# A change to a kernel

A Trainium2 kernel in raw Bass. Each change is traced through the code before it is run; then its result is given, and at the end why.

## The inputs

From the reference program:

~~~python
D_MODEL = 1024
BATCH = 1
SEQ = 256
DEPTH = 2
MIX_WIDTH = D_MODEL
MLA_HEADS = 8
MLA_V = (MIX_WIDTH // 2) // MLA_HEADS
MLA_NOPE = 64
MLA_ROPE = 32
MLA_Q_LORA = D_MODEL // 4
MLA_KV_LORA = D_MODEL // 8
FOX_HEADS = 8
FOX_HEAD_DIM = (MIX_WIDTH // 2) // FOX_HEADS
FOX_W = FOX_HEADS * FOX_HEAD_DIM
IN_SPLITS = (MLA_Q_LORA, MLA_KV_LORA, MLA_ROPE, FOX_W, FOX_W, FOX_W, FOX_HEADS)
IN_COLS = sum(IN_SPLITS)
Q_BLOCK = 128
ROPE_THETA = 10000.0
D_FF = D_MODEL * 7 // 2
N_EXPERTS = 8
TOP_K = 2
EPS = 1e-6
DEPTH_2 = 1
HEAD_DIM = 64
RWKV_HEADS = 8
RWKV_DIM = RWKV_HEADS * HEAD_DIM
LORA_W = 64
LORA_A = 64
LORA_G = 128
RWKV_COLS = 3 * RWKV_DIM + LORA_W + LORA_A + LORA_G
ATTN_PATTERNS = ((128, 1), (512, 4), (2048, 16))
ATTN_HEADS_PER_GROUP = 4
ATTN_HEADS = ATTN_HEADS_PER_GROUP * len(ATTN_PATTERNS)
ATTN_DIM = ATTN_HEADS * HEAD_DIM
ATTN_COLS = 3 * ATTN_DIM
ATTN_OUT_DIM = ATTN_HEADS_PER_GROUP * HEAD_DIM
ROT_DIM = HEAD_DIM // 4
ROPE_THETA_2 = 500000.0
def setup_inputs(seed=0):
    out = dict(first_inputs(seed))
    for name, value in second_inputs(seed + 1).items():
        if name != "x":
            out[name + "_2"] = value
    return out
def setup_inputs(seed=0):
    import zlib
    import numpy as np
    out = dict(_drawn_inputs(seed))
    spreads = {}
    factors = {'q_norm_g': 3.171,
     'norm1_g_2': 2.999,
     'a_gate0_2': 2.722,
     'gn_w_2': 25.458,
     'gn_b_2': 22.396,
     'q_norm_g_2': 6.99,
     'k_norm_g_2': 8.0,
     'b_merge_2': 6.474,
     'b_router_group_2': 33.715,
     'b_router_expert_2': 38.968,
     'norm2_g_2': 7.449}
    for name, (base, spread) in spreads.items():
        noise = np.random.default_rng([zlib.crc32(name.encode()), seed]).standard_normal(out[name].shape)
        drawn = base * np.exp(spread * noise) if base else spread * noise
        out[name] = jnp.asarray(drawn.astype(out[name].dtype))
    for name, factor in factors.items():
        out[name] = (out[name] * factor).astype(out[name].dtype)
    return out
~~~

## The kernel

This version passes the check below. Parts that the changes do not touch are left out, as marked.

~~~python
import itertools
from contextlib import ExitStack, nullcontext
import numpy as np
import concourse.bass as bass
from concourse import mybir
ALU = mybir.AluOpType
ACT = mybir.ActivationFunctionType
F32 = mybir.dt.float32
I32 = mybir.dt.int32
AX = mybir.AxisListType.X
P = 128
D = 1024
DT = D // P
T = 256
TT = T // P
# ... lines 16 to 23 left out
def vector_columns():
# ... lines 25 to 31 left out
    at, out = 0, {}
    for name, n in cols:
        out[name] = slice(at, at + n)
        at += n
# ... lines 36 to 42 stand in the diff
        at += n
    return out, at
STRICT, INCL, UNIT, RESET = slice(768, 832), slice(832, 896), slice(896, 960), slice(960, 1216)
# ... lines 46 to 54 left out
TAB, NTAB = table_columns()
# ... lines 56 to 58 left out
    def up(self, k=1):
        self.count += k
        return self.sem, k
    def at(self, n):
        return self.sem, n + self.base
    def last(self):
        return self.sem, self.base + self.count
# ... lines 66 to 90 left out
    def load(self, sp, j, turn=0):
        p = self.order[j % self.slots]
        at = turn * self.n + (self.first + j)
# ... lines 94 to 111 left out
class Pieces:
# ... lines 113 to 118 left out
    def place(self, j):
        at = self.starts[j % len(self.starts)]
# ... lines 121 to 129 left out
    def load(self, sp, j, turn=0):
# ... lines 131 to 141 left out
        at = (self.turned + turn) * (16 * self.per) + 16 * (j // len(self.arrived) + 1)
# ... lines 143 to 146 left out
SHARED = {"turned_ready": "flip_out",
          "logits_done": "chain_done", "logits_out": "mid_out",
          "final_ready": "chain_done", "final_used": "mid_out", "rounds_over": "exp_done",
          "squares_added": "row_done", "o_squared": "rot_done", "fin_arrived": "ada_arrived", "y_final": "xg_ready",
          "lat_ready": "hidden_ready", "lat_root": "kk_step", "mixed_ready": "hidden_ready", "lora_done": "chain_done", "lora_out": "mid_out", "inputs_ready": "max_ready",
          "g_done": "z_done", "g_out": "z_out", "keys_ready": "kk_step", "key_squares": "state_out",
          "key_sums": "state_done", "key_roots": "inv_out", "prepared": "forget_step", "bonus_ready": "row_out",
          "bonus_sums": "mask_done", "bonus_out": "mask_out", "rot_out": "turn_out", "outer_ready": "act_step",
          "lora_arrived": "ada_arrived", "tab2_arrived": "x_arrived", "router_arrived": "ada_arrived"}
class Core:
    def __init__(self, nc, ctx, dram):
        self.nc, self.dram = nc, dram
        self.counters, self.family = {}, ""
        self.ctx = ctx
        sb = self.persistent
# ... lines 162 to 186 left out
    def counter(self, name):
        name = self.family + SHARED.get(name, name)
        if name not in self.counters:
            self.counters[name] = Counter(self.ctx.enter_context(self.nc.semaphore(name)))
        return self.counters[name]
# ... lines 192 to 199 left out
    def t(self, name):
        return self.tab[:, TAB[name]]
def spread(ap, n):
    return ap.unsqueeze(1).broadcast_to([ap.shape[0], n, ap.shape[1]])
# ... lines 204 to 206 left out
    def link(ins):
        ins.then_inc(*sig.up())
        eng.wait_ge(*sig.last())
# ... lines 210 to 212 left out
    for _ in range(n):
        k.nc.tensor.matmul(bank[:, 0:P], ident, ident, start=True, stop=True)
def dve_modulation(k, dve, loads, slots, l, c_row, product, link, first=0):
# ... lines 216 to 226 left out
ADA_FIRST, ADA_LATE = 8, 12
# ... lines 228 to 234 left out
def stage_setup(k, loads, nxt, side):
    nc = k.nc
    small = k.counter("small_arrived")
    act_step = k.counter("act_step")
    x_arrived = k.counter("x_arrived")
    c_row, product = (k.hT[:, i:i + 4, :].rearrange("p t n -> p (t n)") for i in (0, 4))
    norm = StreamNorm(k, k.bank[0])
    with nc.Block() as block:
        @block.sync
        def _(sp):
            sp.dma_start(c_row, k.dram["c_row"].partition_broadcast(P)).then_inc(*small.up(16))
            sp.dma_start(k.vec[:, :], k.dram["vec"][:, :]).then_inc(*small.up(16))
            for j in range(4):
                loads.load(sp, j)
            sp.dma_start(k.tab[:, :], k.dram["tab"][:, :]).then_inc(*x_arrived.up(16))
            sp.dma_start(k.xT[:, :, :], k.dram["xT"][:, :, :]).then_inc(*x_arrived.up(16))
            for j in range(4, loads.n):
                loads.load(sp, j)
            sp.dma_start(k.router["router1"], k.dram["router1"][:, :, :]).then_inc(*k.counter("router_arrived").up(16))
            nxt.load(sp, 0)
            nxt.load(sp, 1)
            side.head(sp)
        @block.scalar
        def _(act):
            act.wait_ge(*small.at(32))
            nc.scalar.activation(c_row, c_row, ACT.Silu).then_inc(*act_step.up())
            act.wait_ge(*x_arrived.at(32))
            for t in range(DT):
                norm.act_square(act, t, k.xT[:, t, :])
            act.wait_ge(*norm.square_used.at(DT))
            norm.act_root(act)
        @block.tensor
        def _(pe):
            pe.wait_ge(*x_arrived.at(32))
            for t in range(DT):
                norm.pe_sum(pe, t, norm.bank, t == 0, t == DT - 1)
            keep_warm(k, k.bank[7], 32)
        @block.vector
        def _(dve):
            link = linker(dve, k.counter("dve_step"))
            dve.wait_ge(*act_step.at(1))
            dve_modulation(k, dve, loads, range(6), 0, c_row, product, link)
            norm.dve_inverse(dve, link)
            dve_modulation(k, dve, loads, range(6, ADA_FIRST), 0, c_row, product, link)
            dve_bias(k, 0, slice(0, 2 * ADA_FIRST), link)
            dve_amp(k, 0, 0, link)
# ... lines 281 to 287 left out
        at = 0
        for src, n, _ in self.groups:
# ... lines 290 to 292 left out
        k, at = self.k, 0
        for g, (_, n, _) in enumerate(self.groups):
# ... lines 295 to 300 left out
    def dve_var(self, dve, eps=EPS):
        k = self.k
        for g, (_, _, width) in enumerate(self.groups):
# ... lines 304 to 346 left out
    def act_root(self, act, width=D):
# ... lines 348 to 361 left out
class TokenNorm(StreamNorm):
    def pe_sums(self, pe):
        rstd, last = self.k.rstd, 1 + (DT - 1) % 2
# ... lines 365 to 377 left out
    def pe_router(self, pe, weights, bank, tiles, ready):
        R = weights.shape[2]
# ... lines 380 to 388 left out
    S = k.counter
# ... lines 390 to 392 left out
        def sb(name, shape, dt=F32):
            return ctx.enter_context(nc.sbuf_tensor(f"{name}{l}", shape, dt))
# ... lines 395 to 418 left out
        rot_done, rope_ready = S("rot_done"), S("rope_ready")
        forget_step, forget_moved = S("forget_step"), S("forget_moved")
# ... lines 421 to 443 left out
            def _(pool):
                nc.gpsimd.memset(qf[64:96, :, :], 0.0)
                nc.gpsimd.memset(kf[64:96, :, :], 0.0).then_inc(*S("pool_step").up())
                pool.wait_ge(*S("pool_step").at(1))
                nc.gpsimd.memset(qf[96:97, :, :], 1.0)
                nc.gpsimd.memset(kf[64:65, :, :], 1.0).then_inc(*S("pool_step").up())
# ... lines 450 to 621 left out
            def _(sp):
                nxt.head(sp)
# ... lines 624 to 643 left out
            def _(act):
                act.wait_ge(*S("var_ready").at(1))
                nc.scalar.activation(inverse, inverse, ACT.Sqrt).then_inc(*S("lat_root").up())
                for n in range(DT):
                    act.wait_ge(*S("x_out").at(n + 1))
                    nxt_norm.act_own_square(act, n, k.xT[:, n, :])
            @block.vector
            def _(dve):
                v = nc.vector
                link = linker(dve, dve_step)
                dve.wait_ge(*S("sums_ready").at(1))
                link(v.tensor_scalar(inverse, group_sums, 1.0 / 512, EPS, ALU.mult, ALU.add))
                v.reciprocal(inverse, inverse).then_inc(*S("var_ready").up())
                dve.wait_ge(*S("lat_root").at(1))
                for n in range(DT):
                    dve.wait_ge(*(S("tile_done").at(n // 2 + 1) if n % 2 == 0 else loads.done(10 + n // 2)))
                    part, share = parts[n % 2], k.mod[:, l, 16 + n:17 + n]
                    v.tensor_tensor(part, out_banks[n % 4], inverse, ALU.mult).then_inc(*S("tile_out").up())
                    dve.wait_ge(*S("tile_out").last())
                    link(v.scalar_tensor_tensor(k.xT[:, n, :], part[:, 0, :], share, k.xT[:, n, :], ALU.mult, ALU.add))
                    v.scalar_tensor_tensor(k.xT[:, n, :], part[:, 1, :], share, k.xT[:, n, :], ALU.mult, ALU.add)\
                        .then_inc(*S("x_out").up())
                    if 1 <= n < DT - 1:
                        nxt_norm.dve_add(dve, n)
# ... lines 668 to 675 left out
    for part in parts:
# ... lines 677 to 681 left out
def causal_attention(k, kinds, prob, pT, sums, gains, sq, oT):
    nc = k.nc
    S = k.counter
# ... lines 685 to 694 left out
    with nc.Block() as block:
        @block.tensor
        def _(pe):
            def scores(u):
                kind, qb, h0 = units[u]
                q, kk, _, rows = kinds[kind]
# ... lines 701 to 719 left out
            def values(u):
                kind, qb, h0 = units[u]
# ... lines 722 to 745 left out
        def _(act):
# ... lines 747 to 766 left out
            def squares(u):
                kind, qb, h0 = units[u]
# ... lines 769 to 783 left out
        def _(dve):
# ... lines 785 to 791 left out
                    link(v.tensor_tensor(diagonal, diagonal, spread(k.t("causal"), 2), ALU.add))
# ... lines 793 to 801 left out
            def values_out(u):
                kind, qb, h0 = units[u]
# ... lines 804 to 820 left out
def stage_dense(k, l, loads, nxt, norm, nxt_norm):
    nc = k.nc
    S = k.counter
# ... lines 824 to 826 left out
    with ExitStack() as ctx:
        def sb(name, shape):
            return ctx.enter_context(nc.sbuf_tensor(name, shape, F32))
# ... lines 830 to 835 stand in the diff
        own = 24 - ADA_FIRST - ADA_LATE
        side = Loads(side_ring, own + 24, 3)
        with nc.Block() as block:
            @block.sync
            def _(sp):
# ... lines 841 to 852 stand in the diff
                norm.act_shift(act, k.hT, k.mod[:, l, 24:32])
                act.wait_ge(*S("small_arrived").at(16))
                nc.scalar.activation(c_row[:, :], c_row[:, :], ACT.Silu).then_inc(*S("act_step").up())
                for c in range(FFN_CHUNKS):
                    act.wait_ge(*loads.done(where["gate", c]))
                    if c >= 2:
                        act.wait_ge(*hidden_ready.at(c - 1))
                    nc.scalar.activation(silu[:, c % 2, :, :], k.bank[4 + c % 2][:, :].rearrange(
                        "p (t n) -> p t n", t=2), ACT.Silu).then_inc(*silu_done.up())
                nc.scalar.activation(k.rstd[:, 0, 0:1], k.t("eps"), ACT.Sqrt)
                for t in range(DT):
                    act.wait_ge(*S("x_out").at(t + 1))
                    nxt_norm.act_own_square(act, t, k.xT[:, t, :])
            @block.tensor
            def _(pe):
                keep_warm(k, k.bank[7], 8)
                for j, (kind, c) in enumerate(pairs):
# ... lines 870 to 887 left out
                    if c >= 2:
                        pe.wait_ge(*(silu_done if kind == "gate" else hidden_ready).at(c - 1))
# ... lines 890 to 931 left out
def stage_route(k, m, norm_gain, shift, norm, loads=None):
    nc = k.nc
    S = k.counter
    E, W, R = m.experts, m.width, m.router_cols
    dve_step, pe_step, act_step = S("dve_step"), S("pe_step"), S("act_step")
    small = m.small
# ... lines 938 to 943 left out
    with nc.Block() as block:
        @block.sync
        def _(sp):
            if loads is not None:
                for j in range(ISSUED, loads.slots):
                    loads.load(sp, j)
        @block.scalar
        def _(act):
            norm.act_root(act)
            if shift is not None:
                norm.act_shift(act, k.hT, shift)
            for n in range(4):
                tok, q = n // 2, n % 2
                act.wait_ge(*S("turn_done").at(n + 1))
                nc.scalar.activation(m.h_tok[:, tok, q * 512:(q + 1) * 512], turn_banks[n][:, :], ACT.Copy)
            act.wait_ge(*S("logit_step").at(1))
            nc.scalar.activation(col("w"), col("w"), ACT.Exp).then_inc(*S("exp_done").up())
            if m.grouped:
                act.wait_ge(*S("logit_step").at(2))
                nc.scalar.activation(col("gl"), col("gl"), ACT.Exp).then_inc(*S("exp_done").up())
# ... lines 964 to 994 left out
        def _(dve):
# ... lines 996 to 1003 left out
            iota = spread(k.t("iota")[:, 0:E], TT)
            L = col("l", E)
            def first_max(src, n, top, hot, rest):
                link(v.tensor_reduce(top, src, AX, ALU.max))
                link(v.tensor_tensor(hot, src, top.broadcast_to([P, TT, n]), ALU.is_equal))
                idx = col("idx", n)
                link(v.tensor_scalar(idx, hot, -1e6, 1e6, ALU.mult, ALU.add))
                link(v.tensor_tensor(idx, idx, iota[:, :, 0:n], ALU.add))
                link(v.tensor_reduce(col("at"), idx, AX, ALU.min))
                link(v.tensor_tensor(hot, iota[:, :, 0:n], col("at").broadcast_to([P, TT, n]), ALU.is_equal))
# ... lines 1014 to 1024 left out
                    link(v.tensor_tensor(small["hot1"][:, tok, 0:E].rearrange("p (g e) -> p g e", g=G),
                                         spread_last(small["ghot"][:, tok, :], per),
                                         spread_last(small["ghot"][:, tok, :], per), ALU.mult))
                link(v.tensor_tensor(L, L, col("hot1", E), ALU.mult))
                link(v.tensor_scalar(col("hot1", E), col("hot1", E), -NEG, NEG, ALU.mult, ALU.add))
                link(v.tensor_tensor(L, L, col("hot1", E), ALU.add))
# ... lines 1031 to 1037 left out
                v.tensor_scalar(col("at"), col("m1"), 0.0, None, ALU.mult).then_inc(*S("logit_step").up())
            v.tensor_tensor(m.chosen[:, :, :], col("hot1", E), col("hot2", E), ALU.add).then_inc(*S("mask_ready").up())
# ... lines 1040 to 1048 left out
def first_max(k, m, link, src, n, top, hot, rest):
    v, small = k.nc.vector, m.small
    iota, idx, at = spread(k.t("iota")[:, 0:n], TT), small["idx"][:, :, 0:n], small["at"][:, :, :]
# ... lines 1052 to 1059 left out
class TokenRoute:
    def __init__(self, k, m, norm):
        S = k.counter
        self.k, self.m, self.norm = k, m, norm
        self.logits_out, self.logits_turned, self.inverse_ready = S("logits_out"), S("logits_turned"), S("inverse_ready")
        self.tok_turned, self.tok_ready = S("tok_turned"), S("tok_ready")
        self.logit_step, self.exp_done, self.chosen_ready = S("logit_step"), S("exp_done"), S("chosen_ready")
        self.counts_done, self.totals_done, self.fullest_ready = S("counts_done"), S("totals_done"), S("fullest_ready")
        self.turn_banks = [k.bank[i] for i in (2, 3, 6, 7)]
        self.rows = k.rstd[0:m.router_cols, 1, :]
# ... lines 1070 to 1083 left out
    def pe(self, pe):
        k, m, nc = self.k, self.m, self.k.nc
        E, R = m.experts, m.router_cols
# ... lines 1087 to 1101 left out
        nc.tensor.matmul(k.bank[4][:, E:2 * E], k.t("ones"), m.chosen[:, 0, :], start=False, stop=True,
                         skip_group_check=True).then_inc(*self.counts_done.up())
# ... lines 1104 to 1106 left out
        mm.then_inc(*self.totals_done.up())
        pe.wait_ge(*self.tok_ready.at(4))
        pe.wait_ge(*k.counter("picks_ready").at(1))
    def dve(self, dve, link):
        k, m, v = self.k, self.m, self.k.nc.vector
        E, R, G, bias = m.experts, m.router_cols, 4, self.k.router_b
        v.tensor_copy(self.rows, k.bank[1][0:R, 0:T]).then_inc(*self.logits_out.up())
        dve.wait_ge(*self.norm.root_ready.at(1))
        v.reciprocal(m.inverse[:, :], m.inverse[:, :]).then_inc(*self.inverse_ready.up())
        dve.wait_ge(*self.inverse_ready.at(1))
        dve.wait_ge(*self.logits_turned.at(1))
        col = {name: x[:, :, :] for name, x in m.small.items()}
        gl, L, hot1, hot2 = col["gl"], col["l"], col["hot1"], col["hot2"]
# ... lines 1120 to 1126 left out
        for tok in range(TT):
            own = spread_last(m.small["ghot"][:, tok, :], E // G)
            link(v.tensor_tensor(m.small["hot1"][:, tok, :].rearrange("p (g e) -> p g e", g=G), own, own, ALU.mult))
# ... lines 1130 to 1134 left out
        v.tensor_tensor(m.chosen[:, :, :], hot1, hot2, ALU.add).then_inc(*self.chosen_ready.up())
        v.tensor_tensor(col["w"], col["m2"], col["m1"], ALU.subtract).then_inc(*self.logit_step.up())
        dve.wait_ge(*self.logit_step.at(1))
        v.tensor_scalar(col["at"], col["m1"], 0.0, None, ALU.mult).then_inc(*self.logit_step.up())
        dve.wait_ge(*self.chosen_ready.at(1))
        dve.wait_ge(*self.counts_done.at(1))
# ... lines 1141 to 1143 left out
        dve.wait_ge(*self.totals_done.at(1))
# ... lines 1145 to 1149 left out
def gate_weights(k, m, link):
    v, E = k.nc.vector, m.experts
    small = m.small
    w, w1, hot1, hot2 = small["w"][:, :, :], small["w1"][:, :, :], small["hot1"][:, :, :], small["hot2"][:, :, :]
# ... lines 1154 to 1162 left out
def pick_slots(k, m, experts, link):
    W, n = m.width, experts.stop - experts.start
    for t in range(TT):
        own = m.pick[:, t, experts.start * W:experts.stop * W].rearrange("p (e w) -> p e w", e=n)
        last = k.nc.vector.tensor_tensor(own, spread(k.t("iota")[:, 1:W + 1], n), spread_last(m.place[:, t, experts], W),
                                         ALU.is_equal)
        if t < TT - 1 or experts.start:
            link(last)
        else:
            last.then_inc(*k.counter("picks_ready").up())
def pick_rest(k, m, first, link):
    pick_slots(k, m, slice(first, m.experts), link)
    k.nc.vector.memset(m.pick[:, :, m.experts * m.width:m.experts * m.width + P], 0.0)\
        .then_inc(*k.counter("picks_ready").up())
# ... lines 1177 to 1204 left out
def next_round(k, m, link):
    for t in range(TT):
        link(k.nc.vector.tensor_scalar(m.place[:, t, :], m.place[:, t, :], -float(m.width), None, ALU.add))
# ... lines 1208 to 1213 stand in the diff
def rounds_of(k, family, works, per_round, ahead):
    k.family = family
    for i, work in enumerate(works):
        for name, n in per_round.items():
            c = k.counter(name)
# ... lines 1219 to 1231 stand in the diff
        self.sum_bank = (bank[6][:, 0:T], bank[6][:, T:2 * T], bank[7][:, 0:T])
        self.gather_bank, self.spread_bank = (bank[3], bank[4]), (bank[5], bank[4])
        self.gate_banks = bank[6:8]
        self.span = (WIDE, NARROW)
        self.tiles = (WIDE // TILE, NARROW // TILE)
        self.blocks = m.width // TILE
    def pe_gather(self, pe, g, half):
        m, W = self.m, self.m.width
# ... lines 1240 to 1246 stand in the diff
        mm.then_inc(*self.picked.up())
    def pe_spread(self, pe, g):
        m, W = self.m, self.m.width
# ... lines 1250 to 1258 left out
    def pe_project(self, pe, g, first, banks, width, depth=range(DT)):
        for t in depth:
            w = self.loads.ready(pe, first + t, g).rearrange("p (i n) -> p i n", i=QUADS)
# ... lines 1262 to 1268 stand in the diff
        w = self.loads.ready(pe, j, g).rearrange("p (f n) -> p f n", f=2)
        for f2 in range(2):
            n = 2 * (j - 32) + f2
            for r in range(self.blocks):
# ... lines 1273 to 1279 left out
    def pe_expert(self, pe, g, gates, last):
        k, m, looped = self.k, self.m, self.looped
        pe.wait_ge(*self.xg_ready.at(g * 2 + 2))
# ... lines 1283 to 1297 left out
        self.pe_project(pe, g, 24, self.up_bank, NARROW)
        pe.wait_ge(*self.turned_ready.at(g * 6 + 3))
# ... lines 1300 to 1308 stand in the diff
            self.pe_down(pe, g, j)
        if looped:
            self.pe_spread(pe, g)
    def act_expert(self, act, g, gates):
# ... lines 1313 to 1328 left out
    def dve_sums_out(self, dve, g, y_ready):
        dve.wait_ge(*self.loads.done(45, g))
        for r, q in itertools.product(range(self.blocks), (0, 1)):
            last = self.k.nc.vector.tensor_copy(self.m.y[r * TILE:(r + 1) * TILE, q * T:(q + 1) * T],
                                                self.sum_bank[r][q * TILE:(q + 1) * TILE, :])
# ... lines 1334 to 1342 stand in the diff
            dve.wait_ge(*self.spread_done.at(g * 4 + (q + 1)))
            self.k.nc.vector.tensor_tensor(acc[:, 2 * q:2 * q + 2, :],
                                           self.spread_bank[q % 2][:, :].rearrange("p (t n) -> p t n", t=2),
                                           acc[:, 2 * q:2 * q + 2, :], ALU.add).then_inc(*self.acc_done.up())
    def dve_expert(self, dve, g, last):
        v, m = self.k.nc.vector, self.m
        for c in range(2):
            dve.wait_ge(*self.loads.done(15 + 16 * c, g))
            dve.wait_ge(*self.turned_ready.at(g * 6 + 3 * c))
# ... lines 1352 to 1355 left out
            for r in range(self.blocks):
                dve.wait_ge(*self.hidden_ready.at(g * 6 + (3 * c + r + 1)))
# ... lines 1358 to 1366 stand in the diff
    W, G = m.width, m.experts
    main = BlockWork(k, m, loads, False)
    k.family = family
    more = [BlockWork(k, m, part, True) for part in again]
# ... lines 1371 to 1386 left out
    with nc.Block() as block:
        @block.sync
# ... lines 1389 to 1394 stand in the diff
                sp.wait_ge(*loads.done(45, G - 1))
                for work in rounds():
                    for j in range(work.loads.n):
                        work.loads.load(sp, j)
                    with sp.Fori(1, G) as g:
# ... lines 1400 to 1405 stand in the diff
                main.pe_gather(pe, 0, half)
# ... lines 1407 to 1409 left out
            with pe.If(fullest > W):
# ... lines 1411 to 1418 left out
                for work in rounds():
# ... lines 1420 to 1422 left out
                    pe.wait_ge(*k.counter("picks_ready").at(2))
# ... lines 1424 to 1467 left out
        def _(dve):
            v = nc.vector
# ... lines 1470 to 1477 stand in the diff
            def add_gated(link):
                for t in range(DT):
# ... lines 1480 to 1536 left out
class LaneWork:
    def __init__(self, k, m, loads, looped):
        S = k.counter
        self.looped = looped
# ... lines 1541 to 1543 left out
        self.picked, self.xg_ready = S("picked"), S("xg_ready")
# ... lines 1545 to 1549 left out
        self.gather_bank, self.spread_bank = (bank[5], bank[6]), (bank[4], bank[7])
# ... lines 1551 to 1553 left out
    def at(self, j, g):
        return (j, g) if self.looped else (g * self.per_group + j, 0)
# ... lines 1556 to 1565 left out
    def pe_group(self, pe, g, gates=False, last=False):
        k, m, loads, W = self.k, self.m, self.loads, self.m.width
        pe.wait_ge(*self.xg_ready.at(g * 2 + 1))
        for j in range(self.up_end):
            if 2 * j == self.per_proj:
                pe.wait_ge(*self.xg_ready.at(g * 2 + 2))
# ... lines 1572 to 1574 left out
            for i in range(self.depth):
                t = self.depth * (j % self.per_proj) + i
                for e in range(self.lanes):
                    own = slice(e * W, (e + 1) * W)
# ... lines 1579 to 1581 left out
        if gates:
            gate_turns(k, m, pe, 1, self.gate_banks)
            pe.wait_ge(*k.counter("picks_ready").at(2))
# ... lines 1585 to 1596 left out
        for j in range(2 * self.per_half):
            w = loads.ready(pe, *self.at(self.up_end + j, g)).rearrange("p (t e f) -> p t e f", t=self.depth, e=self.lanes)
            half = j // self.per_half
            for i in range(self.depth):
                f = self.depth * (j % self.per_half) + i
                for e in range(self.lanes):
                    own = slice(e * W, (e + 1) * W)
# ... lines 1604 to 1629 left out
    def dve_group(self, dve, g, last=False):
# ... lines 1631 to 1642 left out
        for half in range(2):
# ... lines 1644 to 1653 left out
def stage_lanes(k, m, loads, again, family, out, route):
    nc = k.nc
    S = k.counter
    W = m.width
    main = LaneWork(k, m, loads, False)
    G = m.experts // main.lanes
# ... lines 1660 to 1676 left out
        def _(sp):
            for j in range(ISSUED, loads.slots):
                loads.load(sp, j)
            loads.rest(sp)
            fullest = route.fullest(sp)
            with sp.If(fullest > W):
                sp.wait_ge(*loads.done(loads.n - 1))
                for work in rounds():
                    work.loads.head(sp)
                    work.loads.rest(sp)
                    with sp.Fori(1, G) as g:
                        for j in range(work.loads.n):
                            work.loads.load(sp, j, g)
            for q in range(4):
                sp.wait_ge(*S("x_out").at(q + 1))
                sp.dma_start(out[:, 2 * q:2 * q + 2, :], k.xT[:, 2 * q:2 * q + 2, :]).then_inc(*S("out").up(16))
            sp.wait_ge(*S("out").at(64))
# ... lines 1694 to 1732 left out
        def _(act):
            route.act(act)
            for g in range(G):
                main.act_group(act, g)
                if g == 0:
                    for t in range(TT):
                        gate_out(k, m, act, t, main.gate_banks)
            fullest = route.fullest(act)
            with act.If(fullest > W):
                for work in rounds():
                    for t in range(TT):
                        gate_out(k, m, act, t, work.gate_banks)
                    with act.Fori(0, G) as g:
                        work.act_group(act, g)
# ... lines 1747 to 1804 left out
class Mixture:
    def __init__(self, k, ctx, name, experts, width, router_name, router_cols, grouped, h_tok=None):
        self.name = name
        self.experts, self.width = experts, width
        self.router_name, self.router_cols, self.grouped = router_name, router_cols, grouped
        self.block = width if P % width else P
        def sb(n, shape, dt=F32):
            return ctx.enter_context(k.nc.sbuf_tensor(f"{name}_{n}", shape, dt))
        E = experts
        self.chosen, self.gates, self.place = (sb(n, [P, TT, E]) for n in ("chosen", "gates", "place"))
# ... lines 1815 to 1817 left out
        self.small = {n: sb(n, [P, TT, E]) for n in ("l", "l2", "hot1", "hot2", "idx")}
# ... lines 1819 to 1822 left out
        self.h_tok = sb("h_tok", [P, TT, D]) if h_tok is None else h_tok
        self.acc = sb("acc", [P, DT, T])
        if self.block == P:
            shared = sb("shared", [P, 2 * D])
            self.xg = shared[:, 0:D].rearrange("p (t n) -> p t n", t=DT)
            self.y = shared[:, D:2 * D]
            self.silu, self.hidden = sb("silu", [P, 512]), sb("hidden", [P, 512])
# ... lines 1830 to 1836 stand in the diff
        own = [spare[:, t * E * width:(t + 1) * E * width] for t in range(2048 // (E * width))]
        self.gated = own[0:TT] if len(own) > 1 else own * TT
def stage_wide_mixture(k, m, gain, shift, loads, nxt, residual_gate, norm, nxt_norm):
    nc = k.nc
    stage_route(k, m, gain, shift, norm)
    def head(sp):
        for j in range(nxt.slots):
            sp.wait_ge(*loads.done(32 + j, m.experts - 1))
# ... lines 1845 to 1866 left out
def stage_hybrid(k, loads, nxt, nxt_norm):
    nc = k.nc
    with ExitStack() as ctx:
        def sb(name, shape, dt=F32):
            return ctx.enter_context(nc.sbuf_tensor(f"hyb_{name}", shape, dt))
        mixed = sb("mixed", [P, 14, T])
        gate = sb("gate", [P, 16, T])
# ... lines 1874 to 1894 left out
def hybrid_front(k, loads, rec, gate, qk, v_tok, dilated, tab2, trig):
    nc = k.nc
    S = k.counter
    mixed, g, v_back = rec.mixed, rec.g, rec.v_back
    r, kx, v_ = mixed[:, 0:4, :], mixed[:, 4:8, :], mixed[:, 8:12, :]
    at, bt, rt, kt = rec.at, rec.bt, rec.rt, rec.kt
# ... lines 1901 to 1925 left out
    scaled, rot_done, rot_out = S("scaled"), S("rot_done"), S("rot_out")
# ... lines 1927 to 1934 left out
    with nc.Block() as block:
        @block.sync
        def _(sp):
            sp.dma_start(k.posi[:, :], k.dram["pos2"].partition_broadcast(P)).then_inc(*S("small_arrived").up(16))
            sp.dma_start(lora, k.dram["lora"][:, :]).then_inc(*S("lora_arrived").up(16))
            sp.dma_start(tab2[:, :], k.dram["tab2"][:, :]).then_inc(*S("tab2_arrived").up(16))
            sp.dma_start(dilated, k.dram["dilated"][:, :, :]).then_inc(*S("tab2_arrived").up(16))
            for j in range(HYBRID_RING, ATTN_OUT + HYBRID_RING):
                loads.load(sp, j)
            sp.wait_ge(*S("tab2_arrived").at(32))
# ... lines 1945 to 2182 left out
    S = k.counter
# ... lines 2184 to 2193 left out
        def _(sp):
            sp.dma_start(fin, k.dram["fin"][:, :]).then_inc(*S("fin_arrived").up(16))
            sp.wait_ge(*S("fin_arrived").at(16))
# ... lines 2197 to 2243 left out
        def _(act):
            def exponents(i):
                act.wait_ge(*max_ready.at(i + 1))
                nc.scalar.activation(score[i % 3], score[i % 3], ACT.Exp, bias=sums[:, i % 2:i % 2 + 1],
                                     accum_out=sums[:, 2 + i % 2:3 + i % 2]).then_inc(*exp_done.up())
            def turned_out(i):
                act.wait_ge(*turn_done.at(i + 1))
                if i >= 2:
                    act.wait_ge(*o_done.at(i - 1))
                for b in range(2):
                    last = nc.scalar.activation(pT[i % 2][:, 3 * b:3 * b + 3, :],
                                                k.bank[4 + b][:, 0:3 * P].rearrange("p (i n) -> p i n", i=3),
                                                ACT.Copy)
                last.then_inc(*turn_out.up())
            exponents(0)
            for i in range(N):
                if i + 1 < N:
                    exponents(i + 1)
                turned_out(i)
# ... lines 2263 to 2302 left out
    S = k.counter
    y, bonus, g = rec.y, rec.bonus, rec.g
    sq = k.late[:, LATE, 0:4 * T].rearrange("p (n t) -> p n t", n=4)
    inverse, eps = k.rstd[:, 0, :], rec.tab2[:, 0:1]
    centre, back = fin[:, 0:P], fin[:, P:5 * P].rearrange("p (t m) -> p t m", t=4)
# ... lines 2308 to 2314 left out
    root_ready, inverse_ready, back_done, y_ready = S("lat_root"), S("var_ready"), S("turn_done"), S("y_final")
    with nc.Block() as block:
        @block.sync
        def _(sp):
            sp.dma_start(k.router["router2"], k.dram["router2"][:, :, :]).then_inc(*S("router_arrived").up(16))
            sp.dma_start(k.router_b, k.dram["router_b"].partition_broadcast(P))\
                .then_inc(*S("router_arrived").up(16))
            for j in range(4):
                nxt.load(sp, j)
            loads.load(sp, ATTN_OUT + HYBRID_RING)
            for j in range(4, 10):
                nxt.load(sp, j)
            sp.wait_ge(*loads.done(ATTN_OUT))
            nxt.load(sp, 10)
            for j in range(ATTN_OUT + HYBRID_RING + 1, loads.n):
                loads.load(sp, j)
            for j in range(11, ISSUED):
                nxt.load(sp, j)
# ... lines 2333 to 2391 left out
        def _(act):
            for i in range(2):
                act.wait_ge(*centre_done.at(i + 1))
                nc.scalar.activation(sq[:, pair[i], :], centred[i], ACT.Square).then_inc(*squares_ready.up())
            act.wait_ge(*S("act_step").at(1))
            act.wait_ge(*sums_ready.at(1))
            nc.scalar.activation(inverse, head_sums, ACT.Sqrt, scale=1.0 / HD, bias=eps).then_inc(*root_ready.up())
            for n in range(DT):
                act.wait_ge(*merge_out.at(n + 1))
                nxt_norm.act_own_square(act, n, k.xT[:, n, :])
# ... lines 2402 to 2442 left out
class Recurrence:
# ... lines 2444 to 2446 left out
        self.at, self.bt, self.rt, self.kt = (k.ring[:, 8 + i, :].rearrange("p (n t) -> p n t", n=8)
                                              for i in range(4))
        self.y, self.bonus, self.v = mixed[:, 0:4, :], mixed[:, 4:8, :], mixed[:, 8:12, :]
        self.decay_end = k.rstd[:, 0, 0:32].rearrange("p (n c) -> p n c", n=8)
    def scan(self, loads):
        k = self.k
        nc = k.nc
        S = k.counter
# ... lines 2455 to 2465 left out
        at, bt, rt, kt = self.at, self.bt, self.rt, self.kt
# ... lines 2467 to 2477 left out
        z_done, z_out = S("z_done"), S("z_out")
        state_done, state_out = S("state_done"), S("state_out")
        y_done, y_out = S("y_done"), S("y_out")
# ... lines 2481 to 2529 left out
        with nc.Block() as block:
# ... lines 2531 to 2651 left out
            def _(dve):
# ... lines 2653 to 2655 left out
                def fill(p, i):
                    kind = i // 2
# ... lines 2658 to 2711 left out
def program(nc, dram, out):
    with ExitStack() as ctx:
# ... lines 2714 to 2728 left out
        wide = Pieces(k.ring[:, :, :].rearrange("p s n -> p (s n)"), starts, wide_arrived,
                      ctx.enter_context(nc.semaphore("wide_used")), dram["wide"], widths, follows=loads["mix1"])
# ... lines 2731 to 2755 left out
def columns(a, rows=P):
# ... lines 2757 to 2762 left out
    K, M = w.shape
    return w.reshape(K // P, P, M // T, T).transpose(2, 1, 0, 3).reshape(M // T, P, SLOT)
def ffn_slots(gate, up, down, chunks_per_group):
    E, _, F = gate.shape
# ... lines 2767 to 2772 left out
def lane_slots(gate, up, down, width):
    E, _, F = gate.shape
# ... lines 2775 to 2781 left out
def turned_rows(down):
    wide = down[:QUADS * WIDE].reshape(QUADS, WIDE // TILE, TILE, D)
    narrow = down[QUADS * WIDE:].reshape(QUADS, NARROW // TILE, TILE, D)
    return np.concatenate([part.transpose(1, 0, 2, 3).reshape(-1, D) for part in (wide, narrow)])
def block_pieces(gate, up, down):
    E = gate.shape[0]
# ... lines 2788 to 2794 stand in the diff
    return out
def tables():
    t = np.zeros((P, NTAB), np.float32)
# ... lines 2798 to 2814 left out
    t[64:96, TAB["freq1"].start] = np.tile(f1, 2)
    f2 = np.float32(500000.0) ** (-(np.arange(8, dtype=np.float32) * np.float32(2.0 / 16)))
    t[:, TAB["freq2"].start] = 0
    for h in (0, HD):
        t[h:h + 16, TAB["freq2"].start] = np.tile(f2, 2)
# ... lines 2820 to 2825 stand in the diff
    s, u = np.arange(C)[:, None], np.arange(C)[None, :]
    for i in range(6):
# ... lines 2828 to 2844 left out
def kernel(**inputs):
# ... lines 2846 to 2882 left out
        add(np.concatenate([ukv, np.zeros_like(ukv)], axis=1).reshape(1, P, SLOT))
# ... lines 2884 to 2892 left out
    arrays = {
        "stream": stream, "vec": vec, "tab": tables(), "c_row": x["c"].reshape(D),
        "xT": np.ascontiguousarray(x["x"][0].T.reshape(DT, P, T).transpose(1, 0, 2)),
        "pos1": x["positions"].reshape(T), "pos2": x["positions_2"].reshape(T),
    }
    arrays.update(more_arrays(x))
# ... lines 2899 to 2904 stand in the diff
    return np.ascontiguousarray(got.transpose(2, 1, 0).reshape(1, T, D))
def more_parts(x, add, parts):
# ... lines 2907 to 2927 left out
~~~

## The check

Each version is built for the chip and then run in the instruction-level simulator with its race detector on. The run must end, and the outputs must be finite and agree with the reference within bounds. A version can fail by a data race, a semaphore race, a deadlock, NaN or inf, wrong values, a read of memory that it has not written, or a refusal by the build. The simulator fills memory that was never written with NaN and refuses most reads of bytes that still belong to an earlier tile.

## Change 1, to the kernel above

~~~diff
--- before.py
+++ after.py
@@ -36,7 +36,7 @@
     return out, at
 def table_columns():
     cols = [("ident", 128), ("ones", 128), ("heads2", 128), ("tri", 128), ("rot1", 128), ("rot2", 128),
-            ("freq1", 1), ("freq2", 1), ("causal", 128), ("iota", 128), ("eps", 1)]
+            ("freq1", 1), ("freq2", 1), ("causal", 128), ("iota", 128), ("eps", 1), ("row", 1)]
     at, out = 0, {}
     for name, n in cols:
         out[name] = slice(at, at + n)
@@ -830,6 +830,7 @@
         silu = sb("dense_silu", [P, 2, 2, T])
         hidden = sb("dense_hidden", [P, 2, 2, T])
         c_row, product = sb("ada_c", [P, D]), sb("ada_product", [P, D])
+        zeros = sb("zeros", [P, D])
         side_slots = sb("ada_slots", [P, 3, SLOT])
         side_ring = k.new_ring("ada_slot", [side_slots[:, i, :] for i in range(3)])
         side_ring.skipped = ADA_FIRST + ADA_LATE
@@ -841,12 +842,19 @@
                 sp.dma_start(c_row[:, :], k.dram["c_row"].partition_broadcast(P))\
                     .then_inc(*S("small_arrived").up(16))
                 side.head(sp)
+                sp.wait_ge(*S("pool_step").at(1))
+                for i in range(MOE_ROWS // P):
+                    sp.dma_start(k.dram["rows"][i * P:(i + 1) * P, :], zeros[:, :]).then_inc(*S("zeroed").up(16))
                 for j in range(loads.slots, loads.n):
                     loads.load(sp, j)
                     done = j - loads.slots + 1
                     for i in range((done - 1) * 25 // 28, done * 25 // 28):
                         side.load(sp, side.slots + i)
                 nxt.head(sp)
+                sp.wait_ge(*S("zeroed").last())
+            @block.gpsimd
+            def _(pool):
+                nc.gpsimd.memset(zeros[:, :], 0.0).then_inc(*S("pool_step").up())
             @block.scalar
             def _(act):
                 norm.act_root(act)
@@ -1208,6 +1216,7 @@
 TILE = 32
 QUADS = P // TILE
 QUAD_SLOTS = 32
+MOE_ROWS = 8 * 96
 WIDE, NARROW = 512, 384
 def block_widths():
     return [QUADS * WIDE] * 16 + [QUADS * NARROW] * 16 + [SLOT] * 14
@@ -1219,13 +1228,15 @@
             c.base, c.count = ahead.get(name, 0) + i * n, 0
         yield work
     k.family = ""
+def quarters(rows):
+    return rows.rearrange("p (q j i) -> p j q i", q=QUADS, j=DT)
 class BlockWork:
     def __init__(self, k, m, loads, looped):
         S = k.counter
         self.k, self.m, self.loads, self.looped = k, m, loads, looped
         self.picked, self.xg_ready = S("picked"), S("xg_ready")
         self.silu_done, self.hidden_ready = S("silu_done"), S("hidden_ready")
-        self.turned_ready = S("turned_ready")
+        self.turned_ready, self.rows_arrived = S("turned_ready"), S("rows_arrived")
         self.y_ready, self.spread_done, self.acc_done = S("y_ready"), S("spread_done"), S("acc_done")
         bank = k.bank
         self.gate_bank, self.up_bank = bank[0:3], bank[3:6]
@@ -1240,7 +1251,7 @@
         for i in range(4):
             for t in range(TT):
                 mm = self.k.nc.tensor.matmul(self.gather_bank[half][:, i * W:(i + 1) * W],
-                                             m.h_tok[:, t, (4 * half + i) * P:(4 * half + i + 1) * P],
+                                             quarters(m.h_tok[:, t, :])[:, 4 * half + i],
                                              m.pick[:, t, g * W:(g + 1) * W] if isinstance(g, int) else
                                              m.pick[:, t, bass.ds(g * W, W)],
                                              start=(t == 0), stop=(t == TT - 1))
@@ -1262,7 +1273,7 @@
             for r in range(self.blocks):
                 for i in range(QUADS):
                     mm = self.k.nc.tensor.matmul(banks[r][i * TILE:(i + 1) * TILE, 0:width],
-                                                 self.m.xg[:, t, r * TILE:(r + 1) * TILE], w[:, i, :], start=(t == 0),
+                                                 self.m.xg[:, r, t * TILE:(t + 1) * TILE], w[:, i, :], start=(t == 0),
                                                  stop=(t == DT - 1))
             mm.then_inc(self.loads.used, 1)
     def pe_down(self, pe, g, j):
@@ -1300,9 +1311,7 @@
         for j in range(32, 46):
             if j == 35:
                 pe.wait_ge(*self.hidden_ready.at(g * 6 + 6))
-            if j in (35, 36) and not last:
-                if gates and j == 35:
-                    pe.wait_ge(*k.counter("picks_ready").at(1))
+            if looped and j in (35, 36) and not last:
                 self.pe_gather(pe, g + 1, j - 35)
             if j == 40:
                 pe.wait_ge(*self.turned_ready.at(g * 6 + 6))
@@ -1334,9 +1343,24 @@
         last.then_inc(*y_ready.up())
     def dve_take(self, dve, g, half):
         dve.wait_ge(*self.picked.at(g * 2 + (half + 1)))
-        self.k.nc.vector.tensor_copy(self.m.xg[:, 4 * half:4 * half + 4, :],
-                                     self.gather_bank[half][:, 0:4 * self.m.width].rearrange(
-                                         "p (t n) -> p t n", t=4)).then_inc(*self.xg_ready.up())
+        own = self.m.xg[:, :, :].rearrange("p r (t n) -> p t r n", t=DT)[:, 4 * half:4 * half + 4]
+        self.k.nc.vector.tensor_copy(own, self.gather_bank[half][:, 0:4 * self.m.width].rearrange(
+            "p (t r n) -> p t r n", t=4, r=self.blocks)).then_inc(*self.xg_ready.up())
+    def dve_turn_rows(self, dve, g):
+        m = self.m
+        dve.wait_ge(*self.rows_arrived.at(16 * QUADS * g))
+        for part in (slice(0, 1), slice(1, self.blocks)):
+            self.k.nc.vector.transpose(m.xg[:, part, :].rearrange("p r n -> p (r n)"),
+                                       m.x_rows[:, part, :].rearrange("p r n -> p (r n)"))\
+                .then_inc(*self.xg_ready.up())
+    def load_rows(self, sp, g):
+        k, m, W = self.k, self.m, self.m.width
+        if g == 1:
+            sp.wait_ge(*k.counter("scattered").at(32 * TT))
+        sp.wait_ge(*self.xg_ready.at(g * 2))
+        for q in range(QUADS):
+            rows = k.dram["rows"][g * W:(g + 1) * W, q * T:(q + 1) * T].rearrange("(r i) n -> i r n", i=TILE)
+            sp.dma_start(m.x_rows[q * TILE:(q + 1) * TILE, :, :], rows).then_inc(*self.rows_arrived.up(16))
     def dve_collect(self, dve, g):
         acc = self.m.acc
         for q in range(4):
@@ -1358,9 +1382,24 @@
                 f0 = c * WIDE
                 v.transpose(m.turned[:, r, f0:f0 + self.span[c]], m.hidden[:, r, 0:self.span[c]])\
                     .then_inc(*self.turned_ready.up())
-        if not last:
+        if not last and self.looped:
             self.dve_take(dve, g + 1, 0)
             self.dve_take(dve, g + 1, 1)
+        elif not last:
+            self.dve_turn_rows(dve, g + 1)
+def row_places(k, m, link):
+    v, small, W, E = k.nc.vector, m.small, m.width, m.experts
+    at, over, n = small["l"][:, :, :], small["l2"][:, :, :], small["idx"][:, :, :]
+    link(v.tensor_scalar(over, m.place[:, :, :], W + 0.5, 4096.0, ALU.is_gt, ALU.mult))
+    link(v.scalar_tensor_tensor(at, spread(k.t("iota")[:, 0:E], TT), float(W), m.place[:, :, :], ALU.mult, ALU.add))
+    link(v.tensor_tensor(at, at, over, ALU.add))
+    for r, hot in enumerate(("hot1", "hot2")):
+        link(v.tensor_tensor(n, at, small[hot][:, :, :], ALU.mult))
+        link(v.tensor_reduce(m.row_at[:, :, r:r + 1], n, AX, ALU.add))
+    for t in range(TT):
+        link(v.tensor_scalar(m.spare_row[:, t, :], k.t("row"), float(E * W + t * P), None, ALU.add))
+    v.scalar_tensor_tensor(m.row_int[:, :, :], m.row_at[:, :, :], -1.0, m.spare_row[:, :, :].broadcast_to([P, TT, 2]),
+                           ALU.add, ALU.min).then_inc(*k.counter("rows_placed").up())
 def stage_blocks(k, m, loads, head, again, family, residual_gate, nxt_norm):
     nc = k.nc
     S = k.counter
@@ -1389,6 +1428,8 @@
         def _(sp):
             for g in range(G):
                 for j in range(RING if g == 0 else 0, loads.n):
+                    if j == 20 and g + 1 < G:
+                        main.load_rows(sp, g + 1)
                     loads.load(sp, j, g)
             fullest = sp.value_load(m.fullest_int[0:1, 0:1], min_val=0, max_val=T)
             with sp.If(fullest > W):
@@ -1400,6 +1441,14 @@
                         for j in range(work.loads.n):
                             work.loads.load(sp, j, g)
             head(sp)
+        @block.gpsimd
+        def _(pool):
+            pool.wait_ge(*S("rows_placed").at(1))
+            for t in range(TT):
+                for r in range(2):
+                    nc.gpsimd.indirect_dma_start(k.dram["rows"][:, :], bass.IndirectOffsetOnAxis(
+                        ap=m.row_int[:, t, r:r + 1], axis=0), m.h_tok[:, t, :], None)\
+                        .then_inc(*S("scattered").up(16))
         @block.tensor
         def _(pe):
             for half in range(2):
@@ -1470,8 +1519,10 @@
             link = linker(dve, S("dve_step"))
             for i, c in enumerate(main_primed):
                 v.memset(m.mark[:, i:i + 1], 0.0).then_inc(c.sem, 1)
+            row_places(k, m, link)
             main.dve_take(dve, 0, 0)
             main.dve_take(dve, 0, 1)
+            dve.wait_ge(*S("rows_placed").at(1))
             gate_weights(k, m, link)
             pick_rest(k, m, 1, link)
             gate_slots(k, m, dve)
@@ -1830,7 +1881,10 @@
             self.turned = sb("turned", [P, 4, P])
         else:
             blocks = width // TILE
-            self.xg, self.y = sb("xg", [P, DT, width]), sb("y", [width, D])
+            self.xg, self.y = sb("xg", [P, blocks, DT * TILE]), sb("y", [width, D])
+            self.x_rows = sb("x_rows", [P, blocks, DT * TILE])
+            self.row_at, self.row_int = sb("row_at", [P, TT, 2]), sb("row_int", [P, TT, 2], I32)
+            self.spare_row = sb("spare_row", [P, TT, 1])
             self.silu, self.hidden = sb("silu", [P, blocks, WIDE]), sb("hidden", [P, blocks, WIDE])
             self.turned = sb("turned", [P, blocks, WIDE + NARROW])
         spare = k.hT[:, :, :].rearrange("p t n -> p (t n)")
@@ -2788,7 +2842,7 @@
     wide = QUADS * WIDE
     out = np.empty((E, P * FFN_CHUNKS * 3 * SLOT), np.float32)
     for e in range(E):
-        g, u = gate[e].reshape(DT, P, -1), up[e].reshape(DT, P, -1)
+        g, u = (w[e].reshape(QUADS, DT, TILE, -1).transpose(1, 0, 2, 3).reshape(DT, P, -1) for w in (gate, up))
         pieces = [g[:, :, :wide], u[:, :, :wide], g[:, :, wide:], u[:, :, wide:],
                   turned_rows(down[e]).reshape(-1, 2, P, D).transpose(0, 2, 1, 3)]
         np.concatenate([p.reshape(-1) for p in pieces], out=out[e])
@@ -2820,6 +2874,7 @@
     t[:, TAB["causal"]] = np.where(p[None, :] <= p[:, None], 0, NEG)
     t[:, TAB["iota"]] = p[None, :]
     t[:, TAB["eps"]] = EPS
+    t[:, TAB["row"]] = p[:, None]
     return t
 def recurrence_tables():
     t = np.zeros((P, 1216), np.float32)
@@ -2899,6 +2954,7 @@
     nc = bacc.Bacc("TRN2", target_bir_lowering=False, num_devices=1)
     dram = {n: nc.dram_tensor(n, a.shape, mybir.dt.from_np(a.dtype), kind="ExternalInput").ap()
             for n, a in arrays.items()}
+    dram["rows"] = nc.dram_tensor("rows", (MOE_ROWS + T, D), F32, kind="Internal").ap()
     out = nc.dram_tensor("out", (P, DT, T), F32, kind="ExternalOutput").ap()
     program(nc, dram, out)
     got = run_bass_kernel_spmd(nc, [arrays], core_ids=[0]).results[0]["out"]
~~~

### Trace

1. The hunks in order.
   - `table_columns` gains `("row", 1)`.
   - `stage_dense` gains `zeros` [P, 1024] fp32.
   - Its sync queue waits on `pool_step`, writes 6 blocks of `dram["rows"]` on `zeroed`, and waits for `zeroed` last. Pool clears `zeros`.
   - `MOE_ROWS = 768`, `quarters` and the `rows_arrived` counter are new.
   - `pe_gather` takes `quarters(h_tok)`; `pe_project` indexes `xg[:, r, t*32:(t+1)*32]`.
   - `pe_expert` drops the main gather of expert g+1 and its `picks_ready` wait.
   - `dve_take` is relaid out; `dve_turn_rows` and `load_rows` are new; `dve_expert` branches on `looped`.
   - `row_places` is new, on `rows_placed`. Sync calls `load_rows` at j == 20. Pool issues four indirect DMAs on `scattered`.
   - `Mixture` has a new `xg` shape, plus `x_rows`, `row_at`, `row_int` and `spare_row`.
   - `block_pieces` permutes the gate and up rows; `tables` fills "row"; `rows` is allocated as (1024, 1024).

2. Zeroing. Pool's memset increments `pool_step` once, and SP waits `S("pool_step").at(1)` before reading `zeros`. The name is also used in the attention stage. `small_arrived.at(16)` is reused in the same way after setup waited for 32, so starting values are handled per stage by lines left out. Six DMAs of 128 rows cover rows 0 to 767; 6*16 = 96, and `last()` is evaluated after all six `up(16)` calls, so it asks for 96. The Trainium skill's DMA page says only the full increment means the data landed; with 96 the full sum, it has. The stage ends after it.

3. Row numbers. `pick_slots` compares `iota[:, 1:W+1]` with `place`, so places count from 1. `at = e*96 + place`, plus 4096 where place > 96.5. Multiplying by the one-hot `hot1` or `hot2` and adding leaves a single value; -1 follows. Expert 0 place 1 gives 0; expert 3 place 50 gives 337; expert 7 place 96 gives 767. The spare is 768 + t*128 + p, at least 768, so `min` keeps in-range rows. An overflow gives at least 4192 and takes the spare, at most 1023, inside the 1024 rows. Values are exact integers in fp32 before the int32 write. `k.t("row")` is filled by `tables`. Every producing step is linked, and the last increments `rows_placed`.

4. Scatter. Pool waits `rows_placed` at 1, so `row_int` is complete. `h_tok` was written by ACT in the routing block, which ended earlier, and the passing gather of expert 0 reads the same bytes. Question: do two of the four unordered DMAs hit the same row? For one token, r = 0 and r = 1 name different experts; two tokens of one expert have different places. The skill's DMA page says nothing orders DMAs across engines, so disjointness is what protects them. It fails only where a token overflows in both experts: both DMAs then write the same bytes to its spare row, which nobody reads. A detector that takes the whole `rows` access pattern as each destination would also object; the printed code cannot settle that. This stays a possible fault, not a certain one.

5. Scatter to reads. `load_rows` for g == 1 waits `scattered.at(32*TT)` = 64, equal to 4*16, the full sum. Every later expert's loads follow on the SP queue after that wait. Zeroed rows supply unfilled slots, so nothing unwritten is read from 0 to 767. Closed.

6. The x_rows handshake. Expert 0 puts 2 on `xg_ready`. For g = 1 SP waits 2, then issues four DMAs, 64 on `rows_arrived`; DVE waits 16*4*1 = 64 and makes two transposes, `xg_ready` to 4. For g = 2 SP waits 4, so both transposes finished reading `x_rows`; DVE waits 128. For g = 7 SP waits 14 and DVE waits 448. No later group's increments can fill an earlier wait, because SP holds them behind `xg_ready`. PE waits `g*2 + 2`: 4, 6, ... 16. Totals agree with the earlier two per expert.

7. Overwriting `xg`. Previously `dve_take` waited for `picked`, which came after PE had projected. That wait is gone from the main path. Does DVE overwrite `xg` while PE reads it? In `dve_expert`, c = 1 waits `self.loads.done(15 + 16 * c, g)`, piece 31, and `pe_project(pe, g, 24, ...)` reads pieces 24 to 31, the last xg reads, incrementing `loads.used` on the final matmul of each. The skill's PE page says matmuls complete in order. The turn comes after that wait, so the removal leaves the hazard covered.

8. Layout. `x_rows[q*32+i, r, n]` is token r*32+i, feature q*256+n. A 32x32 block transpose gives partition q*32+a, column j*32+b: token r*32+b, feature q*256+j*32+a. `quarters` makes chunk j hold q*256+j*32+i at q*32+i, and `dve_take` writes the same [t, r, n] order. The weights' reshape (4, 8, 32) transposed (1, 0, 2, 3) gives the same chunk order. `pe_project` reads chunk t, block r. All three agree. The skill's DVE page allows only 32x32 blocks, which is exactly the need; widths 256 and 512 are multiples of 32.

9. Progress. At g = 0 the sync loop starts at `RING`; is j == 20 reached? `RING`'s value is left out; `head` elsewhere waits `loads.done(32 + j)` for j below `nxt.slots`, with 46 pieces, which points to at most 14 slots. `row_places` precedes DVE's wait for `picked` and needs no piece past 20, so SP's wait at 64 resolves.

10. Remaining picks. Expert 0's pick is unchanged. The dropped `picks_ready.at(1)` guarded only gathers of experts 1 onward, which the main path no longer issues. The rounds still wait `at(2)`, and `more` is built after `k.family = family`, so main's fewer `picked` increments do not shift the rounds' counters. `row_places` overwrites `l`, `l2` and `idx`, and `gate_weights` takes `w`, `w1`, `hot1`, `hot2`. Space grows 4 KiB in the dense stage and about 3 KiB in the mixture; the totals cannot be formed.

11. Weighing. No printed line shows a certain fault. The riskiest access is the reading of scattered rows by SP, closed by `scattered.at(32*TT)`; the residue is the four unordered scatters into one tensor and the unseen space and semaphore totals. A pass is the likelier forecast.

Verdict before the run: it passes the check (chance of passing: 68 in 100).

### Result

The version was refused by the build.

~~~text
AssertionError: matmul: the stationary operand (lhsT) lowers to [[2048, 128], [256, 4], [1, 32]], which must be a [K, M] pattern with exactly one free dimension (got 3 dims including the partition dim); slice or rearrange lhsT so its free dims merge (the compiler back end: "RHS AP can only have one free dimension")
  line 1905, in stage_wide_mixture: stage_blocks(k, m, loads, head, again, family, residual_gate, nxt_norm)
  line 1452, in stage_blocks: @block.tensor
  line 1455, in _: main.pe_gather(pe, 0, half)
  line 1253, in pe_gather: mm = self.k.nc.tensor.matmul(self.gather_bank[half][:, i * W:(i + 1) * W],
~~~

## Trying a fix

The message rejects the stationary operand of `pe_gather`: `[[2048, 128], [256, 4], [1, 32]]` has two free dimensions where one is allowed. The changed line `quarters(m.h_tok[:, t, :])[:, 4 * half + i]` keeps four quarters, 256 columns apart, of 32 adjacent columns each. Runs of 32 with step 256 cannot merge into 128; the former slice was one run. A repair must supply single runs while quarter q still lands on partitions 32q to 32q+31, as the transposed rows and permuted weights require. One matmul per quarter does so, writing its own 32 output partitions as `pe_project` already does. Reordering the features instead would touch the weights too. The stationary slice of `xg` in `pe_project` is a single run of 32, so it needs no change.

~~~diff
--- before.py
+++ after.py
@@ -1249,8 +1249,8 @@
     def pe_gather(self, pe, g, half):
         m, W = self.m, self.m.width
-        for i in range(4):
+        for i, q in itertools.product(range(4), range(QUADS)):
             for t in range(TT):
-                mm = self.k.nc.tensor.matmul(self.gather_bank[half][:, i * W:(i + 1) * W],
-                                             quarters(m.h_tok[:, t, :])[:, 4 * half + i],
+                mm = self.k.nc.tensor.matmul(self.gather_bank[half][q * TILE:(q + 1) * TILE, i * W:(i + 1) * W],
+                                             quarters(m.h_tok[:, t, :])[:, 4 * half + i, q],
                                              m.pick[:, t, g * W:(g + 1) * W] if isinstance(g, int) else
                                              m.pick[:, t, bass.ds(g * W, W)],
~~~

Each stationary operand becomes [128, 32] with step 1, and four column tiles fill the same 128 output partitions. Each accumulation pair closes before the next opens in its quadrant, and the last matmul still increments `picked` once. The looped gather grows to four times as many matmuls with register-held offsets, a small build risk. The build stopped here, so the indirect scatters and a race between their spare rows remain untested; these weigh more. Chance of passing: 62 in 100.

The patched version was refused by the build.

~~~text
AssertionError: matmul with a register-addressed operand needs every operand at partition 0; out starts at partition 32
  line 1452, in stage_blocks: @block.tensor
  line 1476, in _: work.pe_expert(pe, g, False, False)
  line 1315, in pe_expert: self.pe_gather(pe, g + 1, j - 35)
  line 1253, in pe_gather: mm = self.k.nc.tensor.matmul(self.gather_bank[half][q * TILE:(q + 1) * TILE, i * W:(i + 1) * W],
~~~

### A second try, on top of the first

The first cause held: the refusal of two free dimensions is gone. The patch fell short, because `pe_gather` also serves the rounds. There `bass.ds(g * W, W)` makes the pick register-addressed, which needs every operand at partition 0, and `q * TILE` put `out` at 32. Natural feature order restores one matmul over 128 adjacent columns; `load_rows` then takes eight runs of 32 columns per quarter, and expert g waits for 16*4*3*g = 192g. The weight permutation goes. A discarded draft with only this ran out of semaphores in `stage_lanes`. The change adds `zeroed`, `scattered`, `rows_placed` and `rows_arrived`, the last once more for the rounds. Sharing across stages covers the first group, and moving `x_arrived` onto `out` frees one for the Pool DMAs of `scattered`.

~~~diff
--- before.py
+++ after.py
@@ -153,5 +153,6 @@
           "key_sums": "state_done", "key_roots": "inv_out", "prepared": "forget_step", "bonus_ready": "row_out",
           "bonus_sums": "mask_done", "bonus_out": "mask_out", "rot_out": "turn_out", "outer_ready": "act_step",
-          "lora_arrived": "ada_arrived", "tab2_arrived": "x_arrived", "router_arrived": "ada_arrived"}
+          "lora_arrived": "ada_arrived", "tab2_arrived": "out", "router_arrived": "ada_arrived",
+          "x_arrived": "out", "zeroed": "out", "rows_arrived": "out", "rows_placed": "max_ready"}
 class Core:
     def __init__(self, nc, ctx, dram):
@@ -1230,5 +1231,5 @@
     k.family = ""
 def quarters(rows):
-    return rows.rearrange("p (q j i) -> p j q i", q=QUADS, j=DT)
+    return rows.rearrange("p (j q i) -> p j q i", q=QUADS, j=DT)
 class BlockWork:
     def __init__(self, k, m, loads, looped):
@@ -1237,5 +1238,5 @@
         self.picked, self.xg_ready = S("picked"), S("xg_ready")
         self.silu_done, self.hidden_ready = S("silu_done"), S("hidden_ready")
-        self.turned_ready, self.rows_arrived = S("turned_ready"), S("rows_arrived")
+        self.turned_ready, self.rows_arrived = S("turned_ready"), None if looped else S("rows_arrived")
         self.y_ready, self.spread_done, self.acc_done = S("y_ready"), S("spread_done"), S("acc_done")
         bank = k.bank
@@ -1249,8 +1250,8 @@
     def pe_gather(self, pe, g, half):
         m, W = self.m, self.m.width
-        for i, q in itertools.product(range(4), range(QUADS)):
+        for i in range(4):
             for t in range(TT):
-                mm = self.k.nc.tensor.matmul(self.gather_bank[half][q * TILE:(q + 1) * TILE, i * W:(i + 1) * W],
-                                             quarters(m.h_tok[:, t, :])[:, 4 * half + i, q],
+                mm = self.k.nc.tensor.matmul(self.gather_bank[half][:, i * W:(i + 1) * W],
+                                             m.h_tok[:, t, (4 * half + i) * P:(4 * half + i + 1) * P],
                                              m.pick[:, t, g * W:(g + 1) * W] if isinstance(g, int) else
                                              m.pick[:, t, bass.ds(g * W, W)],
@@ -1349,5 +1350,5 @@
     def dve_turn_rows(self, dve, g):
         m = self.m
-        dve.wait_ge(*self.rows_arrived.at(16 * QUADS * g))
+        dve.wait_ge(*self.rows_arrived.at(16 * QUADS * self.blocks * g))
         for part in (slice(0, 1), slice(1, self.blocks)):
             self.k.nc.vector.transpose(m.xg[:, part, :].rearrange("p r n -> p (r n)"),
@@ -1359,7 +1360,8 @@
             sp.wait_ge(*k.counter("scattered").at(32 * TT))
         sp.wait_ge(*self.xg_ready.at(g * 2))
-        for q in range(QUADS):
-            rows = k.dram["rows"][g * W:(g + 1) * W, q * T:(q + 1) * T].rearrange("(r i) n -> i r n", i=TILE)
-            sp.dma_start(m.x_rows[q * TILE:(q + 1) * TILE, :, :], rows).then_inc(*self.rows_arrived.up(16))
+        for q, r in itertools.product(range(QUADS), range(self.blocks)):
+            rows = k.dram["rows"][g * W + r * TILE:g * W + (r + 1) * TILE, :]
+            sp.dma_start(m.x_rows[q * TILE:(q + 1) * TILE, r, :].rearrange("p (j i) -> p j i", j=DT),
+                         quarters(rows)[:, :, q, :]).then_inc(*self.rows_arrived.up(16))
     def dve_collect(self, dve, g):
         acc = self.m.acc
@@ -2843,5 +2845,5 @@
     out = np.empty((E, P * FFN_CHUNKS * 3 * SLOT), np.float32)
     for e in range(E):
-        g, u = (w[e].reshape(QUADS, DT, TILE, -1).transpose(1, 0, 2, 3).reshape(DT, P, -1) for w in (gate, up))
+        g, u = gate[e].reshape(DT, P, -1), up[e].reshape(DT, P, -1)
         pieces = [g[:, :, :wide], u[:, :, :wide], g[:, :, wide:], u[:, :, wide:],
                   turned_rows(down[e]).reshape(-1, 2, P, D).transpose(0, 2, 1, 3)]
~~~

Chunks are contiguous and outputs start at partition 0 in both gathers, and the block transpose lands rows in natural feature order. Five added semaphores shrink to one, paid for by the merge of `x_arrived` into `out`, so the total should equal that of the passing kernel. The sharing likely rests on left-out lines that restart counts between stages, and on `max_ready` being idle in the expert stage. The four unordered scatters also remain untested, so confidence is moderate. Chance of passing: 60 in 100.

The patched version passed the check.

The run confirms both matmul refusals gone; it did not run on a chip. The patch cures the fault and gives up the feature permutation: each expert after the first takes 12 row DMAs of 128-byte runs, not 4 of 1024. "A repair must supply single runs" overstates the rule: one constant positive step suffices. The sharing of counters is a guess at left-out lines, and no printed run tests it alone.

## Why change 1 failed

The deciding rule comes from the message: a matmul's stationary operand, outside `perf_mode=DoubleRow`, may have one free dimension, so all its free steps must merge into one step and count. Before the change `(4 * half + i) * P:(4 * half + i + 1) * P` satisfied it.

The second refusal adds its own rule: once one operand of a matmul is addressed by a register, every operand must start at partition 0. The original gather kept to that too, in both paths, because its output and both of its inputs span all 128 partitions.

On a chip. The build refuses this version, so no program exists and nothing reaches a chip.

The trace in hindsight. Step 8 missed the fault. It said "`quarters` makes chunk j hold q*256+j*32+i at q*32+i" and checked that gather, transpose and weights agree on the order. That agreement was correct, but the step took for granted that such a view may be a matmul's `lhsT`, and never wrote the slice as steps and counts. It did test the transpose's operands for legality, but not the matmul's. Step 11's "No printed line shows a certain fault" was therefore false: the `quarters` line and its use in `pe_gather` show it.

Step 4 left open whether a detector would object to four unordered scatters into `rows`. The patched version leaves those scatters alone and passed, so that doubt did not become a failure in the simulator. Step 9 inferred a bound on `RING` from another loop; the deadlock it considered is not what failed.

To carry over. When a change gives a matmul a rearranged stationary operand, write its slice as [step, count] pairs and check that the free dimensions merge into one; agreement of the feature order does not make the operand legal. Check a repair in every path that calls it, the register-addressed one included.
